# A change to a kernel

A Trainium2 kernel in Tile for eight cores. Each change is traced through the code before it is run; then its result is given, and at the end why.

## The inputs

From the reference program:

~~~python
D_MODEL = 1024
BATCH = 1
SEQ = 1024
DEPTH = 1
CHUNK = 64
D_MIX = D_MODEL
A_WIDTH = 512
A_GROUPS = 4
A_GROUP_DIM = A_WIDTH // A_GROUPS
A_BLOCK = 128
B_HEADS = 8
B_HEAD_DIM = 64
B_WIDTH = B_HEADS * B_HEAD_DIM
B_KV_DIM = B_HEAD_DIM
IDX_HEADS = 8
IDX_DIM = 64
TOPK_MAX = 256
Q_BLOCK = 128
NORM_EPS = 1e-6
NEG = -1e30
IN_SIZES = (A_WIDTH, A_WIDTH, A_WIDTH,
            B_WIDTH, B_KV_DIM, B_KV_DIM, B_WIDTH,
            IDX_HEADS * IDX_DIM, IDX_DIM, IDX_HEADS)
D_IN = 3272
kernel_name = "hybrid_sgu_dsa_chunk_causal_block"
_drawn_inputs = setup_float32
def setup_float32(seed: int = 0) -> dict:
    key = jax.random.key(0)
    ks = jax.random.split(key, 11)
    f32 = jnp.float32
    return {
        "x": jax.random.normal(ks[0], (BATCH, SEQ, D_MODEL), f32),
        "norm_gain": 1.0 + 0.02 * jax.random.normal(ks[1], (DEPTH, D_MODEL), f32),
        "w_in": jax.random.normal(ks[2], (DEPTH, D_MODEL, D_IN), f32) * D_MODEL ** -0.5,
        "sgu_norm_gain": 1.0 + 0.02 * jax.random.normal(ks[3], (DEPTH, A_WIDTH), f32),
        "sgu_w": jax.random.normal(ks[4], (DEPTH, A_GROUPS, A_BLOCK, A_BLOCK), f32) * A_BLOCK ** -0.5,
        "sgu_b": 1.0 + 0.1 * jax.random.normal(ks[5], (DEPTH, A_GROUPS, A_BLOCK), f32),
        "q_norm_gain": 1.0 + 0.02 * jax.random.normal(ks[6], (DEPTH, B_HEAD_DIM), f32),
        "k_norm_gain": 1.0 + 0.02 * jax.random.normal(ks[7], (DEPTH, B_HEAD_DIM), f32),
        "idx_k_norm_gain": 1.0 + 0.02 * jax.random.normal(ks[8], (DEPTH, IDX_DIM), f32),
        "branch_norm_gain": 1.0 + 0.02 * jax.random.normal(ks[9], (DEPTH, D_MIX), f32),
        "w_out": jax.random.normal(ks[10], (DEPTH, D_MIX, D_MODEL), f32) * D_MIX ** -0.5,
    }
def setup_float32(seed=0):
    import zlib
    import numpy as np
    out = dict(_drawn_inputs(seed))
    spreads = {}
    factors = {'sgu_norm_gain': 8.0,
     'sgu_b': 2.994,
     'q_norm_gain': 8.0,
     'k_norm_gain': 8.0,
     'branch_norm_gain': 5.554}
    for name, (base, spread) in spreads.items():
        noise = np.random.default_rng([zlib.crc32(name.encode()), seed]).standard_normal(out[name].shape)
        drawn = base * np.exp(spread * noise) if base else spread * noise
        out[name] = __import__('jax').numpy.asarray(drawn.astype(out[name].dtype))
    for name, factor in factors.items():
        out[name] = (out[name] * factor).astype(out[name].dtype)
    return out
def setup_inputs():
    return {k: jnp.asarray(v).astype(jnp.bfloat16) for k, v in setup_float32(0).items()}
~~~

## The kernel

This version passes the check below.

~~~python
import numpy as np
import ml_dtypes
from statistics import NormalDist
import concourse.bass as bass
from concourse import mybir
from concourse.libnrt import (
    TRN2_NUM_CORES_PER_NODE,
    PhysicalAddress,
    get_dma_mask_from_physical,
    logical_to_physical_core_id,
)
from concourse.kernels.custom_comms.mesh import (
    tile_mesh_allgather_device,
    tile_mesh_alltoall_device,
)
F32 = mybir.dt.float32
F32R = mybir.dt.float32r
BF = mybir.dt.bfloat16
F16 = mybir.dt.float16
ACTF = mybir.ActivationFunctionType
ALU = mybir.AluOpType
AX = mybir.AxisListType
GROUPS = [list(range(8))]
NEG = -1e30
EPS = 1e-6
TOPK = 256
CAPS = [0.5, 0.2, 0.1, 0.05, 0.025]
DAMP = [1.0, 0.8, 0.7, 0.6, 0.5]
AIM = 243.5
def input_shard_spec():
    return {}
def _tables():
    bf = ml_dtypes.bfloat16
    ident = np.eye(128, dtype=np.float32)
    p = np.arange(128)
    em = np.zeros((128, 8, 128), np.float32)
    for b in range(8):
        for q in range(16):
            for h in range(8):
                em[b * 16 + q, b, h * 16 + q] = 1.0
    z = np.zeros((128, 240), np.float32)
    z[p, 112 + p % 16] = 1.0
    cb = np.concatenate([em.reshape(128, 1024), z], 1).astype(bf)
    q1 = (p[:, None] % 16 == p[None, :] % 16).astype(np.float32)
    bm = (p[:, None, None] // 16 == np.arange(8)[None, :, None]).astype(np.float32)
    bm = np.broadcast_to(bm, (128, 8, 8)).reshape(128, 64)
    hm = (p[:, None, None] // 16 == np.arange(8)[None, None, :]).astype(np.float32)
    hm = np.broadcast_to(hm, (128, 8, 8)).reshape(128, 64)
    iota = np.broadcast_to(255.0 - np.arange(24, dtype=np.float32), (128, 24))
    cf = np.concatenate([q1, bm, hm, iota], 1).astype(np.float32)
    corr = np.zeros((8, 128, 128), np.float32)
    adm = np.zeros((8, 128, 1024), np.float32)
    rows = np.zeros((8, 128, 32), np.float32)
    alibi = np.zeros((8, 1, 128), np.float32)
    nd = NormalDist()
    keys = np.arange(1024)
    for c in range(8):
        for i in range(128):
            h, r = i // 16, i % 16
            corr[c, i] = -2.0 * 2.0 ** -(h + 1) * np.maximum(p - (16 * c + r), 0)
            b = i // 16
            tok = 128 * b + 16 * c + r
            n = (tok // 64 + 1) * 64
            adm[c, i] = np.where(keys < n, 0.0, NEG)
            nb = 128.0 * (b + 1)
            if n > TOPK:
                zq = nd.inv_cdf(1 - AIM / n)
                f = nd.pdf(zq)
                kk = 1.0 / (n * f)
                cap = 3e38
            else:
                zq, kk, cap = 0.0, 0.0, -1e29
            rows[c, i, 0] = zq
            rows[c, i, 2] = cap
            rows[c, i, 3] = 512.0 / min(512.0, nb)
            for k, v in enumerate(CAPS):
                kd = DAMP[k] * kk
                rows[c, i, 4 + k] = v + AIM * kd
                rows[c, i, 10 + k] = -v + AIM * kd
                rows[c, i, 16 + k] = AIM * kd
                rows[c, i, 22 + k] = kd
        alibi[c, 0] = 128 * c + p
    pc = np.concatenate([corr, adm], 2).astype(bf)
    return (cb, cf, pc, ident.astype(bf), rows, alibi.astype(np.float16),
            ident.astype(np.float16))
def kernel(tc, ins, outs):
    nc = tc.nc
    x = ins["x"][0]
    w = ins["w_in"][0]
    wo = ins["w_out"][0]
    out = outs[0][0]
    t_cb, t_cf, t_pc, t_id, t_rows, t_alibi, t_id16 = _tables()
    d_cb = nc.inline_tensor(t_cb, name="d_cb")
    d_cf = nc.inline_tensor(t_cf, name="d_cf")
    d_pc = nc.inline_tensor(t_pc, name="d_pc")
    d_id = nc.inline_tensor(t_id, name="d_id")
    d_rows = nc.inline_tensor(t_rows, name="d_rows")
    d_alibi = nc.inline_tensor(t_alibi, name="d_alibi")
    d_id16 = nc.inline_tensor(t_id16, name="d_id16")
    pid = nc.sync.partition_id()
    E = mybir.EngineType
    sb = tc.sbuf_pool(name="sb", bufs=1)
    wk = tc.sbuf_pool(name="wk", bufs=2)
    pp = tc.psum_pool(name="pp", bufs=2)
    order = tc.manual_schedule(engines={E.PE, E.Activation, E.DVE, E.Pool, E.SP})
    with sb as sb, wk as wk, pp as pp, order:
        def S(shape, dt, name):
            tag = {"ma": "vn", "ya": "vg", "sv": "qhl", "GT": "lob", "M": "QI"}.get(name, name)
            return sb.tile(shape, dt, name=name, tag=tag)
        def W(shape, dt, tag, bufs=2):
            return wk.tile(shape, dt, name=tag, tag=tag, bufs=bufs)
        def MM(shape, dt=F32):
            return pp.tile(shape, dt, name="mm", tag="mm", bufs=2)
        def SC(shape, dt=F32):
            return pp.tile(shape, dt, name="sc", tag="sc", bufs=2)
        def powm(out_ap, in_ap, n):
            nc.gpsimd.tensor_tensor(out_ap, in_ap, mh[:, 0:n], ALU.pow)
        def wtile(a, b, name):
            tag = {"w_uv": "big16", "w_iq": "w8a", "w_az": "w8a", "w_q": "w8b"}.get(name, name)
            return sb.tile([128, 8, b - a], BF, name=name, tag=tag)
        def wload(eng, a, b, name, t=None):
            if t is None:
                t = wtile(a, b, name)
            eng.dma_start(out=t[:], in_=w[:, a:b].rearrange("(k p) n -> p k n", p=128))
            return t
        def bload(eng, ap, n, name):
            t = S([128, n], BF, name)
            eng.dma_start(out=t[:], in_=ap.partition_broadcast(128))
            return t
        def core(t):
            return t[bass.ds(pid, 1), :, :].rearrange("o p n -> (o p) n")
        idt = S([128, 128], BF, "idt")
        nc.scalar.dma_start(out=idt[:], in_=d_id[:, :])
        ident = idt[:]
        ng = S([8, 128], BF, "ng")
        nc.scalar.dma_start(out=ng[:], in_=ins["norm_gain"][0].rearrange("(k p) -> k p", p=128))
        xs = S([128, 1024], BF, "xs")
        xv = x.rearrange("(b c r) d -> c b r d", b=8, c=8, r=16)
        nc.sync.dma_start(out=xs[:], in_=xv[bass.ds(pid, 1), :, :, :].rearrange("o b r d -> (o b) r d"))
        xb = S([128, 1024], BF, "xb")
        nc.sync.dma_start(out=xb[:], in_=x[bass.ds(pid * 128, 128), :])
        w_ik = wload(nc.sync, 3200, 3272, "w_ik")
        w_iq = wload(nc.sync, 2688, 3200, "w_iq")
        w_kv = wload(nc.sync, 2048, 2176, "w_kv")
        w_q = wload(nc.sync, 1536, 2048, "w_q")
        fill = S([128, 512], BF, "fill")
        nc.vector.memset(fill[:], 0.0)
        fps = pp.tile([128, 512], F32, name="fps", tag="acc1", bufs=1)
        def warm(n, cols=512):
            for _ in range(n):
                nc.tensor.matmul(fps[:, 0:cols], lhsT=fill[:, 0:128], rhs=fill[:, 0:cols], start=True, stop=True, skip_group_check=True)
        mh = S([128, 8], F32, "mh")
        nc.gpsimd.memset(mh[:], -0.5)
        one1 = S([128, 1], F32, "one1")
        nc.gpsimd.memset(one1[:], 1.0)
        one2 = S([128, 1], F32, "one2")
        nc.gpsimd.tensor_tensor(one2[:], one1[:], mh[:, 0:1], ALU.pow)
        gik = bload(nc.gpsimd, ins["idx_k_norm_gain"][0], 64, "gik")
        gk = bload(nc.gpsimd, ins["k_norm_gain"][0], 64, "gk")
        id16 = S([128, 128], F16, "id16")
        nc.gpsimd.dma_start(out=id16[:], in_=d_id16[:, :])
        gq = bload(nc.gpsimd, ins["q_norm_gain"][0], 64, "gq")
        cf = S([128, 280], F32, "cf")
        nc.gpsimd.dma_start(out=cf[:], in_=d_cf[:, :])
        Q1 = cf[:, 0:128]
        BM = cf[:, 128:192].rearrange("p (a b) -> p a b", a=8)
        HM = cf[:, 192:256].rearrange("p (a b) -> p a b", a=8)
        IO = cf[:, 256:280]
        cb = S([128, 1264], BF, "cb")
        nc.gpsimd.dma_start(out=cb[:], in_=d_cb[:, :])
        EM = cb[:, 0:1024].rearrange("p (b m) -> p b m", b=8)
        Z = cb[:, 1024:1264]
        sendk = S([128, 256], BF, "sendk")
        nc.gpsimd.memset(sendk[64:128, 128:256], 0.0)
        send = S([128, 192], BF, "send")
        nc.gpsimd.memset(send[64:128, 0:128], 0.0)
        QT = S([65, 8, 8, 16], F16, "QT")
        for h in range(8):
            nc.gpsimd.memset(QT[64:65, :, h, :], 2.0 ** -(h + 1))
        mixes = [S([128, 4, 8, 16], BF, "mix%d" % i) for i in range(2)]
        for mx in mixes:
            nc.gpsimd.memset(mx[:], 0.0)
        ones = S([128, 128], F32, "ones")
        nc.gpsimd.memset(ones[:], 1.0 / 128)
        onesr = S([128, 128], F32R, "onesr")
        nc.gpsimd.tensor_copy(onesr[:], ones[:])
        idr = S([128, 128], F32R, "idr")
        nc.gpsimd.tensor_copy(idr[:], ident)
        every = S([128, 8, 1024], BF, "every")
        gkq = S([128, 64], F32, "gkq")
        nc.gpsimd.tensor_tensor(gkq[:], gk[:], gq[:], ALU.mult)
        nc.gpsimd.memset(every[:].bitcast(F32), 0.0)
        nc.sync.dma_start(out=send[64:65, 0:128].bitcast(F16), in_=core(d_alibi))
        rowc = S([128, 32], F32, "rowc")
        nc.sync.dma_start(out=rowc[:], in_=core(d_rows))
        pc = S([128, 1152], BF, "pc")
        nc.sync.dma_start(out=pc[:], in_=core(d_pc))
        corr = pc[:, 0:128]
        admt = pc[:, 128:1152]
        warm(9)
        g8p = pp.tile([128, 8], BF, name="g8p", tag="acc0", bufs=1)
        nc.tensor.transpose(g8p[:], ng[:], idt[0:8, 0:8])
        g8 = S([128, 8], F32, "g8")
        nc.vector.tensor_copy(g8[:], g8p[:])
        junk = S([128, 1024], BF, "junk")
        def transposes(xt):
            ps = MM([128, 8, 128], BF)
            for k in range(8):
                nc.tensor.transpose(ps[:, k, :], xt[:, k * 128:(k + 1) * 128], ident)
            return ps
        def msq(xt, nm):
            ms = S([128, 1], F32, "ms" + nm)
            nc.scalar.activation(junk[:], xt[:], ACTF.Square, scale=1.0 / 32.0, accum_out=ms[:])
            return ms
        def e2of(ms, nm):
            e2 = S([128, 1], F32, "e2" + nm)
            nc.vector.tensor_scalar(e2[:], ms[:], EPS, EPS, ALU.add, ALU.mult)
            return e2
        def rstdof(ms, nm):
            mse = S([128, 1], F32, "mse" + nm)
            nc.gpsimd.tensor_scalar(mse[:], ms[:], EPS, 1.0, ALU.add, ALU.mult)
            rstd = S([128, 1], F32, "rstd" + nm)
            powm(rstd[:], mse[:], 1)
            return rstd
        his = S([128, 8, 128], BF, "his")
        los = S([128, 8, 128], BF, "los")
        hib = S([128, 8, 128], BF, "hib")
        lob = S([128, 8, 128], BF, "lob")
        pts = transposes(xs)
        mss = msq(xs, "s")
        prs = []
        for hf in range(2):
            hs = slice(4 * hf, 4 * hf + 4)
            pr = W([128, 4, 128], F32, "prod")
            nc.vector.tensor_tensor(pr[:], pts[:, hs, :], g8[:, hs].unsqueeze(2).to_broadcast([128, 4, 128]), ALU.mult)
            nc.scalar.copy(his[:, hs, :], pr[:])
            prs.append(pr)
        ptb = transposes(xb)
        for hf in range(2):
            hs = slice(4 * hf, 4 * hf + 4)
            nc.vector.tensor_tensor(los[:, hs, :], prs[hf][:], his[:, hs, :], ALU.subtract)
        prs = []
        for hf in range(2):
            hs = slice(4 * hf, 4 * hf + 4)
            pr = W([128, 4, 128], F32, "prod")
            nc.vector.tensor_tensor(pr[:], ptb[:, hs, :], g8[:, hs].unsqueeze(2).to_broadcast([128, 4, 128]), ALU.mult)
            nc.scalar.copy(hib[:, hs, :], pr[:])
            prs.append(pr)
        msb = msq(xb, "b")
        for hf in range(2):
            hs = slice(4 * hf, 4 * hf + 4)
            nc.vector.tensor_tensor(lob[:, hs, :], prs[hf][:], hib[:, hs, :], ALU.subtract)
        e2s = e2of(mss, "s")
        e2b = e2of(msb, "b")
        def proj(ps, srcs, wt, a, b, first=True, last=True):
            n = 8 * len(srcs)
            i = 0
            for t in srcs:
                for k in range(8):
                    nc.tensor.matmul(ps, lhsT=t[:, k, :], rhs=wt[:, k, a:b], start=(first and i == 0), stop=(last and i == n - 1))
                    i += 1
        warm(9)
        piw = pp.tile([128, 8], F32, name="piw", tag="acc0", bufs=1)
        proj(piw[:], [his, los], w_ik, 64, 72)
        wi = S([128, 8], F32, "wi")
        nc.vector.tensor_copy(wi[:], piw[:])
        wd = S([128, 8, 8], F32, "wd")
        nc.vector.tensor_tensor(wd[:], BM, wi[:].unsqueeze(1).to_broadcast([128, 8, 8]), ALU.mult)
        scq = SC([128, 1024])
        piq = scq[:, 0:512]
        proj(piq, [his], w_iq, 0, 512, last=False)
        sck = SC([128, 1024])
        pik = sck[:, 0:64]
        proj(pik, [hib, lob], w_ik, 0, 64)
        st6 = S([128, nc.vector.BN_STATS_DIM], F32, "st6")
        nc.vector.bn_stats(st6[:], pik)
        mv = S([128, nc.vector.BN_AGGR_DIM], F32, "mv")
        nc.vector.bn_aggr(mv[:], st6[:])
        vr = S([128, 1], F32, "vr")
        nc.vector.tensor_scalar(vr[:], mv[:, 1:2], e2b[:], None, ALU.add)
        rski = S([128, 1], F32, "rski")
        powm(rski[:], vr[:], 1)
        kig = S([128, 64], F32, "kig")
        nc.vector.scalar_tensor_tensor(kig[:], pik, mv[:, 0:1], gik[:], ALU.subtract, ALU.mult)
        pw = pp.tile([128, 8, 8], F32, name="pw", tag="acc0", bufs=1)
        nc.tensor.matmul(pw[:].rearrange("p a b -> p (a b)"), lhsT=Q1, rhs=wd[:].rearrange("p a b -> p (a b)"), start=True, stop=True)
        wm = S([128, 8, 8], F32, "wm")
        nc.vector.tensor_tensor(wm[:], pw[:], HM, ALU.mult)
        wq = S([128, 8], F32, "wq")
        nc.vector.tensor_reduce(wq[:], wm[:], AX.X, ALU.add)
        wsg_ = S([128, 8], F32, "wsgn")
        nc.scalar.activation(wsg_[:], wq[:], ACTF.Sign)
        kih = S([128, 2, 64], BF, "kih")
        nc.vector.tensor_scalar(kih[:], kig[:].unsqueeze(1).to_broadcast([128, 2, 64]), rski[:], None, ALU.mult)
        kil = S([128, 64], BF, "kil")
        nc.vector.scalar_tensor_tensor(kil[:], kig[:], rski[:], kih[:, 0, :], ALU.mult, ALU.subtract)
        proj(piq, [los], w_iq, 0, 512, first=False)
        pkt = pp.tile([128, 2, 128], BF, name="pkt", tag="acc0", bufs=1)
        nc.tensor.transpose(pkt[:, 0, :], kih[:].rearrange("p a d -> p (a d)"), ident)
        nc.tensor.transpose(pkt[0:64, 1, :], kil[:], ident)
        nc.vector.tensor_copy(sendk[:, 0:128], pkt[:, 0, :])
        nc.vector.tensor_copy(sendk[0:64, 128:256], pkt[0:64, 1, :])
        GK = S([128, 8, 256], BF, "GK")
        tile_mesh_allgather_device(tc, GK[:], sendk[:], "R p f -> S p R f", replica_groups=GROUPS, stream="gk")
        rstdb = rstdof(msb, "b")
        rstds = rstdof(mss, "s")
        wab = S([128, 8], F32, "wab")
        nc.vector.tensor_tensor(wab[:], wq[:], wsg_[:], ALU.mult)
        ES = S([128, 8, 128], F32R, "ES")
        def es(b):
            nc.gpsimd.tensor_scalar(ES[:, b, :], Z[:, 112 - 16 * b:240 - 16 * b], wsg_[:, b:b + 1], None, ALU.mult)
        es(0)
        pkv = sck[:, 512:640]
        proj(pkv, [hib, lob], w_kv, 0, 128)
        qhl = S([128, 8, 2, 64], BF, "qhl")
        piq3 = piq.rearrange("p (h d) -> p h d", h=8)
        nc.scalar.copy(qhl[:, :, 0, :], piq3)
        nc.vector.tensor_tensor(qhl[:, :, 1, :], piq3, qhl[:, :, 0, :], ALU.subtract)
        ssk = S([128, 1], F32, "ssk")
        nc.scalar.activation(junk[:, 0:64], pkv[:, 0:64], ACTF.Square, scale=0.125, accum_out=ssk[:])
        QI = S([128, 8, 8, 16], BF, "QI")
        for hf in range(2):
            pqt = MM([128, 4, 128], BF)
            for h in range(4):
                nc.tensor.transpose(pqt[:, h, :], qhl[:, 4 * hf + h, :, :].rearrange("p a d -> p (a d)"), ident)
            ev = nc.vector.tensor_copy if hf else nc.scalar.copy
            ev(QI[:, :, 4 * hf:4 * hf + 4, :], pqt[:].rearrange("p h (b q) -> p b h q", b=8))
        nc.scalar.activation(send[:, 128:192], pkv[:, 64:128], ACTF.Copy, scale=rstdb[:])
        vk = S([128, 1], F32, "vk")
        nc.vector.tensor_scalar(vk[:], ssk[:], e2b[:], None, ALU.add)
        rsk = S([128, 1], F32, "rsk")
        powm(rsk[:], vk[:], 1)
        pq = MM([128, 512])
        proj(pq[:], [his], w_q, 0, 512, last=False)
        k16 = S([128, 64], F16, "k16")
        nc.vector.scalar_tensor_tensor(k16[:], pkv[:, 0:64], rsk[:], gkq[:], ALU.mult, ALU.mult)
        pkT = MM([64, 128], F16)
        nc.tensor.transpose(pkT[:], k16[:], id16[:])
        nc.vector.tensor_copy(send[0:64, 0:128].bitcast(F16), pkT[:])
        G = S([128, 8, 192], BF, "G")
        tile_mesh_allgather_device(tc, G[:], send[:], "R p f -> S p R f", replica_groups=GROUPS, stream="kv")
        w_uv = wtile(0, 1024, "w_uv")
        w_o = S([128, 8, 1024], BF, "w_o")
        nc.gpsimd.tensor_copy(w_uv[0:1, 0, 0:1], send[0:1, 0:1])
        for b in range(1, 8):
            es(b)
        gbr = S([128, 1024], BF, "gbr")
        gsg = S([128, 512], BF, "gsg")
        wsg = S([128, 4, 128], BF, "wsg")
        bsg4 = S([4, 128], BF, "bsg4")
        wload(nc.sync, 0, 1024, "w_uv", w_uv)
        nc.sync.dma_start(out=wsg[:], in_=ins["sgu_w"][0].rearrange("g i j -> i g j"))
        nc.sync.dma_start(out=bsg4[:], in_=ins["sgu_b"][0])
        nc.sync.dma_start(out=gsg[:], in_=ins["sgu_norm_gain"][0].partition_broadcast(128))
        w_az = wload(nc.sync, 1024, 1536, "w_az")
        nc.sync.dma_start(out=gbr[:], in_=ins["branch_norm_gain"][0].partition_broadcast(128))
        units = [(b, 0, min(512, 128 * b + 128)) for b in range(8)] + [(b, 512, 128 * b - 384) for b in range(4, 8)]
        acc = [pp.tile([128, 512], F32, name="acc%d" % i, tag="acc%d" % i, bufs=1) for i in range(2)]
        pend = []
        def combine(b, c0, cw, R):
            nc.tensor.matmul(acc[c0 // 512][:, 0:cw], lhsT=ES[:, b, :], rhs=R[:, 0:cw],
                             start=(b == 0 and c0 == 0) or (b == 4 and c0 == 512), stop=(b == 7), skip_group_check=True)
        s = S([128, 1024], F32, "s")
        def stats():
            st = S([128, nc.vector.BN_STATS_DIM], F32, "sst")
            nc.vector.bn_stats(st[:], acc[0][:])
            sa = S([128, nc.vector.BN_AGGR_DIM], F32, "ssa")
            nc.vector.bn_aggr(sa[:], st[:])
            mu = S([128, 1], F32, "mu")
            nc.vector.tensor_tensor(mu[:], sa[:, 0:1], rowc[:, 3:4], ALU.mult)
            e2 = S([128, 1], F32, "se2")
            nc.vector.scalar_tensor_tensor(e2[:], sa[:, 0:1], sa[:, 0:1], sa[:, 1:2], ALU.mult, ALU.add)
            m2 = S([128, 1], F32, "m2")
            nc.vector.tensor_tensor(m2[:], mu[:], mu[:], ALU.mult)
            va = S([128, 1], F32, "va")
            nc.vector.scalar_tensor_tensor(va[:], e2[:], rowc[:, 3:4], m2[:], ALU.mult, ALU.subtract)
            va2 = S([128, 1], F32, "va2")
            nc.gpsimd.tensor_scalar(va2[:], va[:], 1e-30, 0.0, ALU.max, ALU.add)
            rs = S([128, 1], F32, "rs")
            powm(rs[:], va2[:], 1)
            return mu, rs
        lg = None
        for i, (b, c0, cw) in enumerate(units):
            lg = SC([128, 512]) if i % 3 else MM([128, 512])
            lgv = lg[:, 0:cw]
            R = W([128, 512], F32R, "R", bufs=5)
            j0, j1 = c0 // 128, (c0 + cw) // 128
            qb = QI[:, b, :, :].rearrange("p h q -> p (h q)")
            nc.tensor.matmul(lgv, lhsT=qb, rhs=GK[:, j0:j1, 0:128], start=True, stop=False)
            nc.tensor.matmul(lgv, lhsT=qb[0:64, :], rhs=GK[0:64, j0:j1, 128:256], start=False, stop=True)
            if i % 2 == 0 or i == 11:
                nc.scalar.activation(R[:, 0:cw], lgv, ACTF.Relu, scale=wab[:, b:b + 1])
            else:
                nc.vector.tensor_scalar(R[:, 0:cw], lgv, 0.0, wab[:, b:b + 1], ALU.max, ALU.mult)
            pend.append((b, c0, cw, R))
            if len(pend) > 2:
                combine(*pend.pop(0))
            if i == 10:
                mu, rs = stats()
                nc.vector.tensor_tensor(s[:, 0:512], acc[0][:], admt[:, 0:512], ALU.add)
        while pend:
            combine(*pend.pop(0))
        VV = S([128, 8, 2, 64], BF, "VV")
        nc.gpsimd.tensor_copy(VV[:], G[:, :, 128:192].unsqueeze(2).to_broadcast([128, 8, 2, 64]))
        nc.scalar.preload_act_table_set("gelu_apprx_tanh_and_others")
        pv = SC([128, 4, 128])
        proj(pv[:].rearrange("p g c -> p (g c)"), [hib], w_uv, 512, 1024)
        pb4 = MM([128, 4], BF)
        nc.tensor.transpose(pb4[:], bsg4[:], ident[0:4, 0:4])
        bsg = S([128, 4], F32, "bsg")
        nc.scalar.copy(bsg[:], pb4[:])
        pws = MM([128, 4, 128], BF)
        for g in range(4):
            nc.tensor.transpose(pws[:, g, :], wsg[:, g, :], ident)
        WT = S([128, 4, 128], BF, "WT")
        nc.scalar.copy(WT[:], pws[:])
        nc.gpsimd.memset(WT[64:128, :, 0:64], 0.0)
        vg = S([128, 4, 128], F32, "vg")
        vs = S([128, 8], F32, "vs")
        for g in range(4):
            nc.scalar.activation(vg[:, g, :], pv[:, g, :], ACTF.Gelu_apprx_tanh, scale=rstdb[:], accum_out=vs[:, g:g + 1])
        proj(pq[:], [los], w_q, 0, 512, first=False)
        for g in range(4):
            nc.scalar.activation(junk[:, 0:128], vg[:, g, :], ACTF.Square, accum_out=vs[:, 4 + g:5 + g])
        sq = W([128, 8, 64], F32, "sq", 1)
        pq3 = pq[:].rearrange("p (h d) -> p h d", h=8)
        nc.scalar.activation(sq[:], pq3, ACTF.Square, scale=0.125)
        pu = SC([128, 512])
        proj(pu[:], [hib], w_uv, 0, 512)
        w_bz = wload(nc.sync, 2176, 2688, "w_bz")
        nc.sync.dma_start(out=w_o[:], in_=wo.rearrange("(k p) n -> p k n", p=128))
        ug = S([128, 512], F32, "ug")
        nc.scalar.activation(ug[:], pu[:], ACTF.Gelu_apprx_tanh, scale=rstdb[:])
        vs2 = S([128, 8], F32, "vs2")
        nc.gpsimd.tensor_scalar(vs2[:], vs[:], 1.0 / 128, 0.0, ALU.mult, ALU.add)
        vmm = S([128, 4], F32, "vmm")
        nc.gpsimd.tensor_tensor(vmm[:], vs2[:, 0:4], vs2[:, 0:4], ALU.mult)
        vvv = S([128, 4], F32, "vvv")
        nc.gpsimd.tensor_tensor(vvv[:], vs2[:, 4:8], vmm[:], ALU.subtract)
        vve = S([128, 4], F32, "vve")
        nc.gpsimd.tensor_scalar(vve[:], vvv[:], 0.0, EPS, ALU.max, ALU.add)
        vrs = S([128, 4], F32, "vrs")
        powm(vrs[:], vve[:], 4)
        vmr = S([128, 4], F32, "vmr")
        nc.gpsimd.tensor_tensor(vmr[:], vs2[:, 0:4], vrs[:], ALU.mult)
        vmn = S([128, 4], F32, "vmn")
        nc.gpsimd.tensor_scalar(vmn[:], vmr[:], -1.0, 0.0, ALU.mult, ALU.add)
        pza = SC([128, 512])
        proj(pza[:], [hib], w_az, 0, 512)
        nc.vector.tensor_tensor(s[:, 512:1024], acc[1][:], admt[:, 512:1024], ALU.add)
        s16 = S([128, 1024], F16, "s16")
        nit = len(CAPS)
        th = S([128, 8], F32, "th")
        nc.vector.scalar_tensor_tensor(th[:, 0:1], mu[:], rs[:], rowc[:, 0:1], ALU.mult, ALU.add)
        nc.vector.tensor_scalar(s16[:], s[:], rs[:], -60000.0, ALU.mult, ALU.max)
        thm = S([128, 8], F32, "thm")
        cnt = S([128, 8], F32, "cnt")
        stp = S([128, 8], F32, "stp")
        GE = S([128, 1024], BF, "GE")
        ssq = S([128, 8], F32, "ssq")
        vq = S([128, 8], F32, "vq")
        rsq = S([128, 8], F32, "rsq")
        q16 = S([128, 8, 64], F16, "q16")
        for i in range(nit + 1):
            cur = th[:, i:i + 1]
            nc.vector.tensor_scalar(GE[:], s16[:], cur, None, ALU.is_ge, ALU.add, accum_out=cnt[:, i:i + 1])
            if i == nit:
                break
            nc.vector.tensor_scalar(thm[:, i:i + 1], cur, rowc[:, 16 + i:17 + i], None, ALU.subtract)
            nc.vector.tensor_scalar(stp[:, i:i + 1], cnt[:, i:i + 1], rowc[:, 22 + i:23 + i], rowc[:, 4 + i:5 + i], ALU.mult, ALU.min)
            nc.vector.scalar_tensor_tensor(th[:, i + 1:i + 2], stp[:, i:i + 1], rowc[:, 10 + i:11 + i], thm[:, i:i + 1], ALU.max, ALU.add)
            if i == 3:
                nc.vector.tensor_reduce(ssq[:], sq[:], AX.X, ALU.add)
                nc.vector.tensor_scalar(vq[:], ssq[:], e2s[:], 64.0, ALU.add, ALU.mult)
                powm(rsq[:], vq[:], 8)
        nc.vector.tensor_tensor(q16[:], pq3, rsq[:].unsqueeze(2).to_broadcast([128, 8, 64]), ALU.mult)
        pzb = SC([128, 512])
        proj(pzb[:], [his], w_bz, 0, 512)
        pQT = MM([64, 8, 128], F16)
        for h in range(8):
            nc.tensor.transpose(pQT[:, h, :], q16[:, h, :], id16[:])
        vn = S([128, 4, 128], F32, "vn")
        vb = S([128, 4, 128], BF, "vb")
        sv = S([128, 4, 128], F32, "sv")
        ya = S([128, 4, 128], F32, "ya")
        ssy = S([128, 4], F32, "ssy")
        sye = S([128, 4], F32, "sye")
        yrs = S([128, 4], F32, "yrs")
        ma = S([128, 4, 128], F32, "ma")
        mab = S([128, 4, 128], BF, "mab")
        sza = S([128, 512], F32, "sza")
        szb = S([128, 512], F32, "szb")
        zga = S([128, 512], F32, "zga")
        zgb = S([128, 512], BF, "zgb")
        def fl(t, hf):
            return t[:, 2 * hf:2 * hf + 2, :].rearrange("p g c -> p (g c)")
        def a_vn(hf):
            for g in (2 * hf, 2 * hf + 1):
                nc.scalar.activation(vn[:, g, :], vg[:, g, :], ACTF.Identity, scale=vrs[:, g:g + 1], bias=vmn[:, g:g + 1])
            nc.gpsimd.tensor_tensor(fl(vb, hf), fl(vn, hf), gsg[:, 256 * hf:256 * hf + 256], ALU.mult)
        def a_sg(hf):
            psg = MM([128, 2, 128])
            for k in range(2):
                nc.tensor.matmul(psg[:, k, :], lhsT=WT[:, 2 * hf + k, :], rhs=vb[:, 2 * hf + k, :], start=True, stop=True)
            for k in range(2):
                g = 2 * hf + k
                nc.scalar.activation(sv[:, g, :], psg[:, k, :], ACTF.Identity, bias=bsg[:, g:g + 1])
            nc.gpsimd.tensor_tensor(fl(ya, hf), ug[:, 256 * hf:256 * hf + 256], fl(sv, hf), ALU.mult)
        def a_rms(hf):
            gs = slice(2 * hf, 2 * hf + 2)
            for g in (2 * hf, 2 * hf + 1):
                nc.scalar.activation(junk[:, 0:128], ya[:, g, :], ACTF.Square, scale=128.0 ** -0.5, accum_out=ssy[:, g:g + 1])
            nc.gpsimd.tensor_tensor(fl(ma, hf), fl(ya, hf), zga[:, 256 * hf:256 * hf + 256], ALU.mult)
            nc.gpsimd.tensor_scalar(sye[:, gs], ssy[:, gs], EPS, 1.0, ALU.add, ALU.mult)
            powm(yrs[:, gs], sye[:, gs], 2)
        def a_mab(hf):
            gs = slice(2 * hf, 2 * hf + 2)
            nc.gpsimd.tensor_tensor(mab[:, gs, :], ma[:, gs, :], yrs[:, gs].unsqueeze(2).to_broadcast([128, 2, 128]), ALU.mult)
        den = S([128, 8], F32, "den")
        d2 = S([128, 8], F32R, "d2")
        nmx = S([128, 8], F32, "nmx")
        ob = S([128, 1024], BF, "ob")
        chunk = {0: 0, 1: 0, 2: 2, 3: 2, 4: 4, 5: 4, 6: 4, 7: 4}
        M = S([128, 1024], BF, "M")
        obank = {}
        tiles = {}
        def filler(ps, nf, cols=512):
            for _ in range(nf):
                nc.tensor.matmul(ps[:, 0:cols], lhsT=fill[:, 0:128], rhs=fill[:, 0:cols], start=True, stop=True, skip_group_check=True)
        def scores(b, ps, msk):
            n = 128 * (b + 1)
            qb = QT[:, b, :, :].rearrange("p h q -> p (h q)")
            for c0 in range(0, n, 512):
                cw = min(512, n - c0)
                j0, j1 = c0 // 128, (c0 + cw) // 128
                nc.tensor.matmul(ps[:, c0:c0 + cw], lhsT=qb, rhs=G[0:65, j0:j1, 0:128].bitcast(F16), start=True, stop=False, skip_group_check=True)
                if c0 + cw == n:
                    nc.tensor.matmul(ps[:, n - 128:n], lhsT=ident, rhs=corr, start=False, stop=False, skip_group_check=True)
                nc.tensor.matmul(ps[:, c0:c0 + cw], lhsT=EM[:, b, :], rhs=msk[:, c0:c0 + cw], start=False, stop=True, skip_group_check=True)
            tiles[b] = ps
        def soft(b):
            n = 128 * (b + 1)
            ps = tiles[b]
            nc.vector.tensor_reduce(nmx[:, b:b + 1], ps[:, 0:n], AX.X, ALU.max, negate=True)
            P = W([128, 1024], BF, "P", bufs=3)
            nc.scalar.activation(P[:, 0:n], ps[:, 0:n], ACTF.Exp, bias=nmx[:, b:b + 1], accum_out=den[:, b:b + 1])
            tiles[b] = P
        def turn(b, evac):
            P = tiles[b]
            pT = MM([128, 8, 128], BF)
            for j in range(b + 1):
                nc.tensor.transpose(pT[:, j, :], P[:, 128 * j:128 * j + 128], ident)
            PT = W([128, 8, 128], BF, "PT", bufs=3)
            evac(PT[:, 0:b + 1, :], pT[:, 0:b + 1, :])
            tiles[b] = PT
        def values(b):
            PT = tiles[b]
            c = chunk[b]
            if c not in obank:
                obank[c] = pp.tile([128, 4, 128], F32, name="o%d" % c, tag="acc%d" % (c == 4), bufs=1)
            o = obank[c][:, b - c, :]
            for j in range(b + 1):
                nc.tensor.matmul(o, lhsT=VV[:, j, :, :].rearrange("p a d -> p (a d)"), rhs=PT[:, j, :], start=(j == 0), stop=(j == b), skip_group_check=True)
        norms = {}
        def norm_a(b0, nb):
            bs = slice(b0, b0 + nb)
            o = obank[b0][:, 0:nb, :]
            nc.vector.scalar_tensor_tensor(d2[:, bs], den[:, bs], EPS * 128, den[:, bs], ALU.mult, ALU.mult)
            osq = W([128, 4, 128], F32R, "osq")
            nc.scalar.activation(osq[:, 0:nb, :], o, ACTF.Square)
            og = W([128, 4, 4, 16], F32, "og")
            ov = o.rearrange("p b (h e q) -> p h e b q", e=2, q=16)
            for e in range(2):
                r = slice(64 * e, 64 * e + 64)
                nc.vector.tensor_tensor(og[r, :, 0:nb, :], ov[r, :, e, :, :], GT[r, :, bs, :], ALU.mult)
            norms[b0] = (osq, og)
        def norm_b(b0, nb, mix):
            bs = slice(b0, b0 + nb)
            osq, og = norms[b0]
            pn = MM([128, 4, 128])
            nc.tensor.matmul(pn[:, 0:nb, :], lhsT=onesr[:], rhs=osq[:, 0:nb, :], start=True, stop=False, skip_group_check=True)
            for k in range(nb):
                b = b0 + k
                nc.tensor.matmul(pn[:, k, :], lhsT=d2[:, b:b + 1].to_broadcast([128, 128]), rhs=idr[:], start=False, stop=(k == nb - 1), skip_group_check=True)
            lnr = W([128, 4, 128], F32, "lnr")
            nc.scalar.activation(lnr[:, 0:nb, :], pn[:, 0:nb, :], ACTF.Ln)
            rT = W([128, 4, 128], F32, "rT")
            nc.scalar.activation(rT[:, 0:nb, :], lnr[:, 0:nb, :], ACTF.Exp, scale=-0.5)
            rv = rT[:, 0:nb, :].rearrange("p b (h e q) -> p h e b q", e=2, q=16)
            for e in range(2):
                r = slice(64 * e, 64 * e + 64)
                nc.vector.tensor_tensor(mix[r, :, bs, :], og[r, :, 0:nb, :], rv[r, :, e, :, :], ALU.mult)
        def base(i):
            nc.tensor.matmul(po[i][:], lhsT=ident, rhs=xs[:, 512 * i:512 * i + 512], start=True, stop=False, skip_group_check=True)
            for g in range(4):
                nc.tensor.matmul(po[i][:], lhsT=maL[:, g, :, :].rearrange("p r q -> p (r q)"), rhs=w_o[:, g, 512 * i:512 * i + 512], start=False, stop=False, skip_group_check=True)
        def project(mix):
            for i in range(2):
                for g in range(4):
                    nc.tensor.matmul(po[i][:], lhsT=mix[:, g, :, :].rearrange("p b q -> p (b q)"), rhs=w_o[:, 4 + g, 512 * i:512 * i + 512], start=False, stop=(g == 3), skip_group_check=True)
        def emit(b0, nb):
            rows = slice(16 * b0, 16 * (b0 + nb))
            nc.vector.tensor_copy(ob[rows, 0:512], po[0][rows, :])
            nc.scalar.copy(ob[rows, 512:1024], po[1][rows, :])
        ovw = out.rearrange("(b c r) d -> b r c d", b=8, c=8, r=16)
        def store(b, eng):
            eng.dma_start(out=ovw[b], in_=every[16 * b:16 * b + 16, :, :])
        V, A = nc.vector.tensor_copy, nc.scalar.copy
        a_vn(0)
        a_vn(1)
        nc.scalar.activation(sza[:], pza[:], ACTF.Silu, scale=rstdb[:])
        nc.scalar.activation(szb[:], pzb[:], ACTF.Silu, scale=rstds[:])
        nc.gpsimd.tensor_tensor(zga[:], sza[:], gbr[:, 0:512], ALU.mult)
        nc.gpsimd.tensor_tensor(zgb[:], szb[:], gbr[:, 512:1024], ALU.mult)
        for hf in range(2):
            nc.scalar.copy(QT[0:64, :, 4 * hf:4 * hf + 4, :], pQT[:, 4 * hf:4 * hf + 4, :].rearrange("p h (b q) -> p b h q", b=8))
        nc.scalar.preload_act_table_set("natural_log_exp_and_others")
        fp2 = pp.tile([128, 512], F32, name="fp2", tag="acc0", bufs=1)
        filler(fp2, 7)
        s01 = pp.tile([128, 512], F32, name="s01", tag="acc1", bufs=1)
        scores(0, s01[:, 0:128], admt)
        scores(1, s01[:, 128:384], admt)
        a_sg(0)
        a_sg(1)
        filler(fp2, 3)
        s2 = S([128, 1024], F32, "s2")
        nc.vector.scalar_tensor_tensor(s2[:], GE[:], NEG, s[:], ALU.mult, ALU.add)
        cand = S([128, 64], F32, "cand")
        s2v = s2[:].rearrange("p (k e) -> p e k", e=8)
        for e in range(8):
            nc.vector.max(cand[:, 8 * e:8 * e + 8], s2v[:, e, :])
        v24 = S([128, 24], F32, "v24")
        for k in range(3):
            nc.vector.max(v24[:, 8 * k:8 * k + 8], cand[:])
            if k < 2:
                nxt = S([128, 64], F32, "cand%d" % k)
                nc.vector.match_replace(nxt[:], v24[:, 8 * k:8 * k + 8], cand[:], NEG)
                cand = nxt
                nc.vector.tensor_reduce(nmx[:, k:k + 1], tiles[k], AX.X, ALU.max, negate=True)
        for b in (0, 1):
            n = 128 * (b + 1)
            P = W([128, 1024], BF, "P", bufs=3)
            nc.scalar.activation(P[:, 0:n], tiles[b], ACTF.Exp, bias=nmx[:, b:b + 1], accum_out=den[:, b:b + 1])
            tiles[b] = P
        cc = S([128, 1], F32, "cc")
        nc.vector.tensor_scalar(cc[:], cnt[:, nit:nit + 1], 232.0, 255.0, ALU.max, ALU.min)
        j24 = S([128, 24], F32, "j24")
        tf = S([128, 1], F32, "tf")
        nc.vector.scalar_tensor_tensor(j24[:], IO, cc[:], v24[:], ALU.is_equal, ALU.mult, accum_out=tf[:])
        tf2 = S([128, 1], F32, "tf2")
        nc.vector.tensor_tensor(tf2[:], tf[:], rowc[:, 2:3], ALU.min)
        nc.vector.tensor_scalar(M[:], s[:], tf2[:], NEG, ALU.is_lt, ALU.mult)
        pgz = MM([128, 4, 128], BF)
        for g in range(4):
            nc.tensor.transpose(pgz[:, g, :], zgb[:, g * 128:(g + 1) * 128], ident)
        GT = S([128, 4, 8, 16], F32, "GT")
        nc.scalar.copy(GT[:].rearrange("p h b q -> p h (b q)"), pgz[:])
        filler(fp2, 2)
        pT = MM([128, 8, 128], BF)
        nc.tensor.transpose(pT[:, 0, :], tiles[0][:, 0:128], ident)
        for j in range(2):
            nc.tensor.transpose(pT[:, 1 + j, :], tiles[1][:, 128 * j:128 * j + 128], ident)
        PT = W([128, 8, 128], BF, "PT", bufs=3)
        nc.scalar.copy(PT[:, 0:3, :], pT[:, 0:3, :])
        tiles[0] = PT
        tiles[1] = PT[:, 1:3, :]
        a_rms(0)
        a_rms(1)
        a_mab(0)
        a_mab(1)
        fp3 = SC([128, 512])
        filler(fp3, 1)
        scores(7, SC([128, 1024]), M)
        soft(7)
        scores(6, SC([128, 1024]), M)
        values(0)
        values(1)
        pma = MM([128, 4, 128], BF)
        for g in range(4):
            nc.tensor.transpose(pma[:, g, :], mab[:, g, :], ident)
        maT = S([128, 8, 64], BF, "maT")
        nc.scalar.copy(maT[:].rearrange("p s (g q) -> p s g q", g=4), pma[:].rearrange("p g (s q) -> p s g q", s=8))
        maG = S([128, 8, 64], BF, "maG")
        tile_mesh_alltoall_device(tc, maG[:], maT[:], replica_groups=GROUPS)
        maL = S([128, 4, 8, 16], BF, "maL")
        nc.gpsimd.tensor_copy(maL[:], maG[:].rearrange("p r (g q) -> p g r q", g=4))
        soft(6)
        turn(7, V)
        scores(5, SC([128, 1024]), M)
        soft(5)
        values(7)
        norm_a(0, 2)
        turn(6, V)
        scores(4, SC([128, 1024]), M)
        soft(4)
        values(6)
        norm_b(0, 2, mixes[0])
        turn(5, V)
        scores(3, SC([128, 1024]), M)
        soft(3)
        values(5)
        turn(4, V)
        scores(2, MM([128, 512]), M)
        soft(2)
        values(4)
        norm_a(4, 4)
        po = [SC([128, 512])]
        base(0)
        turn(3, V)
        norm_b(4, 4, mixes[0])
        values(3)
        turn(2, V)
        values(2)
        norm_a(2, 2)
        po.append(SC([128, 512]))
        base(1)
        norm_b(2, 2, mixes[1])
        project(mixes[0])
        emit(4, 4)
        emit(0, 2)
        project(mixes[1])
        emit(2, 2)
        parts = [slice(64, 128), slice(0, 32), slice(32, 64)]
        with tc.collective(replica_groups=GROUPS, shared_outs=[every[:]], sems=3, stream="out") as cc:
            for arm in tc.SwitchCoreId([E.Pool], n=2 * TRN2_NUM_CORES_PER_NODE):
                rank = arm.logical % 8
                first = arm.logical - rank
                phys = [logical_to_physical_core_id(first + r, arm.node_id_4, trn_type="TRN2") for r in range(8)]
                masks = [get_dma_mask_from_physical(p, phys[0]) for p in phys]
                dst = PhysicalAddress.from_phys(phys[0], node_id=arm.node_id_4)
                for k, rows in enumerate(parts):
                    cc.remote_dma(every[rows, rank, :], ob[rows, :], remote_sem=cc.sems[k],
                                  pid=dst.pnc, routing_id=dst.rid, dma_engine_mask=masks[rank])
                if rank == 0:
                    for k, rows in enumerate(parts):
                        cc.wait_inc(cc.sems[k], sum(bin(m).count("1") for m in masks), acquire=[every[rows, :, :]])
        for b in (4, 5, 6, 7, 0, 1):
            store(b, nc.sync)
        store(2, nc.sync)
        store(3, nc.scalar)
~~~

## The check

Each version is built for the chip and then run in the instruction-level simulator with its race detector on. The run must end, and the outputs must be finite and agree with the reference within bounds. A version can fail by a data race, a semaphore race, a deadlock, NaN or inf, wrong values, a read of memory that it has not written, or a refusal by the build. The simulator fills memory that was never written with NaN and refuses most reads of bytes that still belong to an earlier tile. Tile gives a tile its slot at its first write; tiles of one tag take their slots in the order in which the code first writes them, while other ready work may be reordered; a deadlock over slots is found when the kernel is built.

## Change 1, to the kernel above

~~~diff
--- before.py
+++ after.py
@@ -506,16 +506,16 @@
                 g = 2 * hf + k
                 nc.scalar.activation(sv[:, g, :], psg[:, k, :], ACTF.Identity, bias=bsg[:, g:g + 1])
             nc.gpsimd.tensor_tensor(fl(ya, hf), ug[:, 256 * hf:256 * hf + 256], fl(sv, hf), ALU.mult)
-        def a_rms(hf):
-            gs = slice(2 * hf, 2 * hf + 2)
-            for g in (2 * hf, 2 * hf + 1):
+        def a_rms():
+            for g in range(4):
                 nc.scalar.activation(junk[:, 0:128], ya[:, g, :], ACTF.Square, scale=128.0 ** -0.5, accum_out=ssy[:, g:g + 1])
-            nc.gpsimd.tensor_tensor(fl(ma, hf), fl(ya, hf), zga[:, 256 * hf:256 * hf + 256], ALU.mult)
-            nc.gpsimd.tensor_scalar(sye[:, gs], ssy[:, gs], EPS, 1.0, ALU.add, ALU.mult)
-            powm(yrs[:, gs], sye[:, gs], 2)
-        def a_mab(hf):
-            gs = slice(2 * hf, 2 * hf + 2)
-            nc.gpsimd.tensor_tensor(mab[:, gs, :], ma[:, gs, :], yrs[:, gs].unsqueeze(2).to_broadcast([128, 2, 128]), ALU.mult)
+            for hf in range(2):
+                nc.gpsimd.tensor_tensor(fl(ma, hf), fl(ya, hf), zga[:, 256 * hf:256 * hf + 256], ALU.mult)
+            nc.gpsimd.tensor_scalar(sye[:], ssy[:], EPS, 1.0, ALU.add, ALU.mult)
+            powm(yrs[:], sye[:], 4)
+            for hf in range(2):
+                gs = slice(2 * hf, 2 * hf + 2)
+                nc.gpsimd.tensor_tensor(mab[:, gs, :], ma[:, gs, :], yrs[:, gs].unsqueeze(2).to_broadcast([128, 2, 128]), ALU.mult)
         den = S([128, 8], F32, "den")
         d2 = S([128, 8], F32R, "d2")
         nmx = S([128, 8], F32, "nmx")
@@ -538,20 +538,22 @@
                     nc.tensor.matmul(ps[:, n - 128:n], lhsT=ident, rhs=corr, start=False, stop=False, skip_group_check=True)
                 nc.tensor.matmul(ps[:, c0:c0 + cw], lhsT=EM[:, b, :], rhs=msk[:, c0:c0 + cw], start=False, stop=True, skip_group_check=True)
             tiles[b] = ps
-        def soft(b):
+        def red(b):
+            nc.vector.tensor_reduce(nmx[:, b:b + 1], tiles[b][:, 0:128 * (b + 1)], AX.X, ALU.max, negate=True)
+        def ex(b):
             n = 128 * (b + 1)
-            ps = tiles[b]
-            nc.vector.tensor_reduce(nmx[:, b:b + 1], ps[:, 0:n], AX.X, ALU.max, negate=True)
-            P = W([128, 1024], BF, "P", bufs=3)
-            nc.scalar.activation(P[:, 0:n], ps[:, 0:n], ACTF.Exp, bias=nmx[:, b:b + 1], accum_out=den[:, b:b + 1])
+            P = W([128, 1024], BF, "P", bufs=4)
+            nc.scalar.activation(P[:, 0:n], tiles[b][:, 0:n], ACTF.Exp, bias=nmx[:, b:b + 1], accum_out=den[:, b:b + 1])
             tiles[b] = P
-        def turn(b, evac):
+        def turn(b):
             P = tiles[b]
             pT = MM([128, 8, 128], BF)
             for j in range(b + 1):
                 nc.tensor.transpose(pT[:, j, :], P[:, 128 * j:128 * j + 128], ident)
+            tiles[b] = pT
+        def evac(b, f):
             PT = W([128, 8, 128], BF, "PT", bufs=3)
-            evac(PT[:, 0:b + 1, :], pT[:, 0:b + 1, :])
+            f(PT[:, 0:b + 1, :], tiles[b][:, 0:b + 1, :])
             tiles[b] = PT
         def values(b):
             PT = tiles[b]
@@ -562,34 +564,38 @@
             for j in range(b + 1):
                 nc.tensor.matmul(o, lhsT=VV[:, j, :, :].rearrange("p a d -> p (a d)"), rhs=PT[:, j, :], start=(j == 0), stop=(j == b), skip_group_check=True)
         norms = {}
-        def norm_a(b0, nb):
+        def n_sq(b0, nb):
+            osq = W([128, 4, 128], F32R, "osq")
+            nc.scalar.activation(osq[:, 0:nb, :], obank[b0][:, 0:nb, :], ACTF.Square)
+            norms[b0] = [osq]
+        def n_og(b0, nb):
             bs = slice(b0, b0 + nb)
-            o = obank[b0][:, 0:nb, :]
             nc.vector.scalar_tensor_tensor(d2[:, bs], den[:, bs], EPS * 128, den[:, bs], ALU.mult, ALU.mult)
-            osq = W([128, 4, 128], F32R, "osq")
-            nc.scalar.activation(osq[:, 0:nb, :], o, ACTF.Square)
             og = W([128, 4, 4, 16], F32, "og")
-            ov = o.rearrange("p b (h e q) -> p h e b q", e=2, q=16)
+            ov = obank[b0][:, 0:nb, :].rearrange("p b (h e q) -> p h e b q", e=2, q=16)
             for e in range(2):
                 r = slice(64 * e, 64 * e + 64)
                 nc.vector.tensor_tensor(og[r, :, 0:nb, :], ov[r, :, e, :, :], GT[r, :, bs, :], ALU.mult)
-            norms[b0] = (osq, og)
-        def norm_b(b0, nb, mix):
-            bs = slice(b0, b0 + nb)
-            osq, og = norms[b0]
+            norms[b0].append(og)
+        def n_pe(b0, nb):
             pn = MM([128, 4, 128])
-            nc.tensor.matmul(pn[:, 0:nb, :], lhsT=onesr[:], rhs=osq[:, 0:nb, :], start=True, stop=False, skip_group_check=True)
+            nc.tensor.matmul(pn[:, 0:nb, :], lhsT=onesr[:], rhs=norms[b0][0][:, 0:nb, :], start=True, stop=False, skip_group_check=True)
             for k in range(nb):
                 b = b0 + k
                 nc.tensor.matmul(pn[:, k, :], lhsT=d2[:, b:b + 1].to_broadcast([128, 128]), rhs=idr[:], start=False, stop=(k == nb - 1), skip_group_check=True)
+            norms[b0].append(pn)
+        def n_act(b0, nb):
             lnr = W([128, 4, 128], F32, "lnr")
-            nc.scalar.activation(lnr[:, 0:nb, :], pn[:, 0:nb, :], ACTF.Ln)
+            nc.scalar.activation(lnr[:, 0:nb, :], norms[b0][2][:, 0:nb, :], ACTF.Ln)
             rT = W([128, 4, 128], F32, "rT")
             nc.scalar.activation(rT[:, 0:nb, :], lnr[:, 0:nb, :], ACTF.Exp, scale=-0.5)
-            rv = rT[:, 0:nb, :].rearrange("p b (h e q) -> p h e b q", e=2, q=16)
+            norms[b0].append(rT)
+        def n_mix(b0, nb, mix):
+            bs = slice(b0, b0 + nb)
+            rv = norms[b0][3][:, 0:nb, :].rearrange("p b (h e q) -> p h e b q", e=2, q=16)
             for e in range(2):
                 r = slice(64 * e, 64 * e + 64)
-                nc.vector.tensor_tensor(mix[r, :, bs, :], og[r, :, 0:nb, :], rv[r, :, e, :, :], ALU.mult)
+                nc.vector.tensor_tensor(mix[r, :, bs, :], norms[b0][1][r, :, 0:nb, :], rv[r, :, e, :, :], ALU.mult)
         def base(i):
             nc.tensor.matmul(po[i][:], lhsT=ident, rhs=xs[:, 512 * i:512 * i + 512], start=True, stop=False, skip_group_check=True)
             for g in range(4):
@@ -598,8 +604,7 @@
             for i in range(2):
                 for g in range(4):
                     nc.tensor.matmul(po[i][:], lhsT=mix[:, g, :, :].rearrange("p b q -> p (b q)"), rhs=w_o[:, 4 + g, 512 * i:512 * i + 512], start=False, stop=(g == 3), skip_group_check=True)
-        def emit(b0, nb):
-            rows = slice(16 * b0, 16 * (b0 + nb))
+        def emit(rows):
             nc.vector.tensor_copy(ob[rows, 0:512], po[0][rows, :])
             nc.scalar.copy(ob[rows, 512:1024], po[1][rows, :])
         ovw = out.rearrange("(b c r) d -> b r c d", b=8, c=8, r=16)
@@ -639,7 +644,7 @@
                 nc.vector.tensor_reduce(nmx[:, k:k + 1], tiles[k], AX.X, ALU.max, negate=True)
         for b in (0, 1):
             n = 128 * (b + 1)
-            P = W([128, 1024], BF, "P", bufs=3)
+            P = W([128, 1024], BF, "P", bufs=4)
             nc.scalar.activation(P[:, 0:n], tiles[b], ACTF.Exp, bias=nmx[:, b:b + 1], accum_out=den[:, b:b + 1])
             tiles[b] = P
         cc = S([128, 1], F32, "cc")
@@ -653,28 +658,33 @@
         pgz = MM([128, 4, 128], BF)
         for g in range(4):
             nc.tensor.transpose(pgz[:, g, :], zgb[:, g * 128:(g + 1) * 128], ident)
-        GT = S([128, 4, 8, 16], F32, "GT")
-        nc.scalar.copy(GT[:].rearrange("p h b q -> p h (b q)"), pgz[:])
         filler(fp2, 2)
         pT = MM([128, 8, 128], BF)
         nc.tensor.transpose(pT[:, 0, :], tiles[0][:, 0:128], ident)
         for j in range(2):
             nc.tensor.transpose(pT[:, 1 + j, :], tiles[1][:, 128 * j:128 * j + 128], ident)
+        a_rms()
         PT = W([128, 8, 128], BF, "PT", bufs=3)
         nc.scalar.copy(PT[:, 0:3, :], pT[:, 0:3, :])
         tiles[0] = PT
         tiles[1] = PT[:, 1:3, :]
-        a_rms(0)
-        a_rms(1)
-        a_mab(0)
-        a_mab(1)
+        GT = S([128, 4, 8, 16], F32, "GT")
+        nc.scalar.copy(GT[:].rearrange("p h b q -> p h (b q)"), pgz[:])
         fp3 = SC([128, 512])
         filler(fp3, 1)
         scores(7, SC([128, 1024]), M)
-        soft(7)
         scores(6, SC([128, 1024]), M)
+        red(7)
+        red(6)
         values(0)
         values(1)
+        ex(7)
+        ex(6)
+        n_sq(0, 2)
+        n_og(0, 2)
+        filler(MM([128, 512]), 3)
+        turn(7)
+        evac(7, V)
         pma = MM([128, 4, 128], BF)
         for g in range(4):
             nc.tensor.transpose(pma[:, g, :], mab[:, g, :], ident)
@@ -684,42 +694,55 @@
         tile_mesh_alltoall_device(tc, maG[:], maT[:], replica_groups=GROUPS)
         maL = S([128, 4, 8, 16], BF, "maL")
         nc.gpsimd.tensor_copy(maL[:], maG[:].rearrange("p r (g q) -> p g r q", g=4))
-        soft(6)
-        turn(7, V)
         scores(5, SC([128, 1024]), M)
-        soft(5)
+        scores(4, SC([128, 1024]), M)
+        red(5)
+        red(4)
+        turn(6)
+        evac(6, V)
         values(7)
-        norm_a(0, 2)
-        turn(6, V)
-        scores(4, SC([128, 1024]), M)
-        soft(4)
+        ex(5)
+        ex(4)
+        scores(3, SC([128, 1024]), M)
         values(6)
-        norm_b(0, 2, mixes[0])
-        turn(5, V)
-        scores(3, SC([128, 1024]), M)
-        soft(3)
+        n_pe(0, 2)
+        red(3)
+        scores(2, SC([128, 512]), M)
+        red(2)
+        turn(5)
+        evac(5, V)
+        ex(3)
+        n_act(0, 2)
+        turn(4)
+        evac(4, V)
+        ex(2)
         values(5)
-        turn(4, V)
-        scores(2, MM([128, 512]), M)
-        soft(2)
         values(4)
-        norm_a(4, 4)
+        n_sq(4, 4)
+        turn(3)
+        evac(3, V)
+        turn(2)
+        evac(2, V)
+        n_og(4, 4)
         po = [SC([128, 512])]
         base(0)
-        turn(3, V)
-        norm_b(4, 4, mixes[0])
         values(3)
-        turn(2, V)
         values(2)
-        norm_a(2, 2)
+        n_pe(4, 4)
+        n_sq(2, 2)
+        n_act(4, 4)
+        n_og(2, 2)
+        n_mix(0, 2, mixes[0])
+        n_mix(4, 4, mixes[0])
+        n_pe(2, 2)
+        n_act(2, 2)
         po.append(SC([128, 512]))
         base(1)
-        norm_b(2, 2, mixes[1])
         project(mixes[0])
-        emit(4, 4)
-        emit(0, 2)
+        n_mix(2, 2, mixes[1])
+        emit(slice(0, 128))
         project(mixes[1])
-        emit(2, 2)
+        emit(slice(32, 64))
         parts = [slice(64, 128), slice(0, 32), slice(32, 64)]
         with tc.collective(replica_groups=GROUPS, shared_outs=[every[:]], sems=3, stream="out") as cc:
             for arm in tc.SwitchCoreId([E.Pool], n=2 * TRN2_NUM_CORES_PER_NODE):
~~~

### Trace

1. The diff, hunk by hunk.
   - `a_rms` loses its argument: four `Square` into `ssy`, two `ma` products, one `sye`, one `powm(..., 4)`, two `mab` products.
   - `soft` splits into `red` (DVE) and `ex` (ACT); tag `P` goes to `bufs=4`, in the `b in (0, 1)` loop too.
   - `turn` splits into `turn` (PE, into an `mm` tile) and `evac` (into `PT`).
   - `norm_a`/`norm_b` become `n_sq`, `n_og`, `n_pe`, `n_act`, `n_mix`, passing `osq, og, pn, rT` through the list `norms[b0]`.
   - `emit` takes a row slice.
   - `GT` is written after `PT` and `a_rms`.
   - The tail is reordered: scores in pairs, `scores(2)` from tag `sc`, a filler in `mm`, and the three norm groups interleaved.

2. `a_rms`. `sye[:]` is [128,4], `powm(yrs[:], sye[:], 4)` reads `mh[:, 0:4]` of 8 columns, and all four `ssy` columns are written by the loop above it. Every Pool operand is SBUF. `ya` and `zga` are whole by then. `mab` is read by the `pma` transposes much later. Nothing is left unwritten.

3. Space. `P` grows by 2048 bytes per partition. Summing the `sb` tags with 32-byte padding: constants, `every`, `pc` and `junk` up to `g8` give 57280; the hi/lo tiles and the small tiles up to `kil` bring 66976; `GK`, `ES`, `qhl`, `QI` and `G` bring 82720; `big16` and `w_o` bring 115488; the remaining tiles to `maL` bring 166912. The `wk` tags are `prod` 4096, `R` 10240, `sq` 2048, `P` 8192, `PT` 6144, `osq` 4096, `og` 2048, `lnr` 4096 and `rT` 4096, which is 45056. The total is 211968 bytes. The Trainium skill's SBUF page puts the usable size at about 208 KiB. About 1 KiB is left, so the printed tiles fit; small allocations by the helpers are not printed.

4. Tag `sc`, two slots of two banks. Do the paired scores starve? `fp3` has no reader. `scores(7)` and `scores(6)` hold both slots. `scores(5)` needs `red(7)` and `ex(7)`, both earlier in the code; `scores(4)` needs `red(6)` and `ex(6)`, also earlier. `scores(3)` follows `ex(5)`, `ex(4)`. `scores(2)` asks for [128,512], uses 384 columns, and takes the other of those slots. `po[0]` follows `ex(3)` and `po[1]` follows `ex(2)`. Each release stands before the demand.

5. Tag `mm`, two slots. `pgz` and `pT` are live until `GT` and `PT` are copied on ACT. The filler takes one, `turn(7)` the other, `pma` follows the filler, `turn(6)` follows `evac(7, V)`, and `n_pe(0, 2)` follows the `maT` copy. `turn(5)` follows `evac(6)`. `turn(4)` needs `pn` of group 0 released, and `n_act(0, 2)` stands just above it, with its PE input already issued. `turn(3)` and `turn(2)` follow `evac(5)` and `evac(4)`; `n_pe(4, 4)` and `n_pe(2, 2)` follow `evac(3)` and `evac(2)`. No cycle here.

6. Tag `P`, four slots: P0, P1, P7, P6, then P5 after P0 was transposed, P4 after P1, P3 after `turn(7)`, P2 after `turn(6)`. Tag `PT`, three slots: PT01, PT7, PT6; PT5 after `values(0)`/`values(1)`; PT4 after `values(7)`; PT3 after `values(6)`; PT2 after `values(5)`, which PE issues before `turn(2)`. All in order.

7. Accumulator banks. `o0` (acc0) is read by `n_sq(0, 2)` and `n_og(0, 2)` before `values(3)` and `values(2)` need `o2` on acc0; `o4` on acc1 was preceded by `s01`, read by the first exps. The order is sound.

8. Norm lists. `norms[0]` grows as [osq, og, pn, rT], in the order `n_sq`, `n_og`, `n_pe`, `n_act`; the indices 0, 1, 2, 3 match. Group 4 runs `n_sq, n_og, n_pe, n_act`. Group 2 runs `n_sq, n_og, n_pe, n_act`. Every index finds its tile.

9. The norm tags, from `W`, whose default is `bufs=2`. `osq`: groups 0, 4, 2; the third needs group 0's `osq` freed by `n_pe(0, 2)`, which is long past. `lnr`: each is consumed by the next ACT instruction. `rT`: the third, in `n_act(2, 2)`, needs `n_mix(0, 2, mixes[0])`, which stands before it and is on another engine. These three close.

10. `og` is `W([128, 4, 4, 16], F32, "og")`, two slots. Does its third writer come after a release? First tile: `n_og(0, 2)`. Second: `n_og(4, 4)`. Third: `n_og(2, 2)`. The only reader of an `og` is `n_mix`. The code order on DVE is `n_og(0, 2)`, `n_og(4, 4)`, `n_og(2, 2)`, `n_mix(0, 2, mixes[0])`, `n_mix(4, 4, mixes[0])`. At the third write, group 0's and group 4's tiles both still have their reader ahead of them. Sharing cannot help: two slots, two live tiles.

11. Could `n_mix(0, 2)` move ahead? It does not depend on `n_og(2, 2)`: its `rT` comes from `n_act(0, 2)`, issued earlier. If the DVE stream were freely reordered, the cycle would open. But the kernel runs under `tc.manual_schedule(engines={E.PE, E.Activation, E.DVE, E.Pool, E.SP})`, and DVE is in that set, so its queue holds the written order. The Trainium skill's PSUM page states that the VectorE queue is strict FIFO, so the hardware does not pass the blocked instruction either. `n_og(2, 2)` waits for a slot that only a later DVE instruction frees.

12. Did the old code have this? There `norm_a(0,2)`, `norm_b(0,2)`, `norm_a(4,4)`, `norm_b(4,4)`, `norm_a(2,2)` ran in turn, so at most one earlier `og` was live. The split removed that spacing.

13. `emit(slice(0, 128))` copies all rows of both `po` tiles after `project(mixes[0])`; rows 32 to 63 are provisional and rewritten by `emit(slice(32, 64))`. `mixes[0]` is zeroed there, so they are finite. The send of rows 32 to 63 reads `ob` after the second copy.

14. Weighing. The slot cycle on `og` is fixed by the written DVE order and appears on every schedule that keeps it; the build would find it. The remaining margin for a pass is a scheduler that hoists `n_mix(0, 2)`, and the tight space total is a lesser risk. The forecast is a deadlock over the slots of `og`.

Verdict before the run: it deadlocks (chance of passing: 8 in 100).

### Result

The version deadlocked.

~~~text
concourse.bass_interp.DeadlockException: Deadlock detected!
Tile og_979 (needed by I-980, InstTensorTensor from kernel.py::578) is waiting for a slot of tag 'og' (without tag= or offset=, a tile's tag is its name) of pool 'wk' (bufs=2); all of that tag's slots are held by og_804, og_949.
Tile rT_992 (needed by I-993, InstActivation from kernel.py::591) is waiting for a slot of tag 'rT' (without tag= or offset=, a tile's tag is its name) of pool 'wk' (bufs=2); all of that tag's slots are held by rT_910, rT_976.
If the tiles on a line above must be live at the same time, raise bufs= for their tag or give some of them another tag.
Core 0, ins I-981, InstTensorTensor from kernel.py::578 deadlocked waiting for instruction I-980, InstTensorTensor from kernel.py::578 to start in instruction I-981
Core 0, ins I-982, InstTensorTensor from kernel.py::598 deadlocked waiting for instruction I-981, InstTensorTensor from kernel.py::578 to start in instruction I-982
Core 0, ins I-983, InstTensorTensor from kernel.py::598 deadlocked waiting for instruction I-982, InstTensorTensor from kernel.py::598 to start in instruction I-983
Core 0, ins I-984, InstTensorTensor from kernel.py::598 deadlocked waiting for instruction I-983, InstTensorTensor from kernel.py::598 to start in instruction I-984
Core 0, ins I-1000, InstMatmult from kernel.py::606 deadlocked waiting for instruction I-985, InstTensorTensor from kernel.py::598 to complete in instruction I-1000
Core 0, ins I-1000, InstMatmult from kernel.py::606 deadlocked waiting for instruction I-982, InstTensorTensor from kernel.py::598 to complete in instruction I-1000
Core 0, ins I-1001, InstMatmult from kernel.py::606 deadlocked wa
~~~

## Trying a fix

Steps 10 and 11 found it: `og_979`, the write of `n_og(2, 2)`, waits for `og_804` and `og_949`. `rT_992` waits behind the same stuck `n_mix(0, 2, mixes[0])`. The repair puts that call before `n_og(2, 2)`; a third slot needs 1024 bytes, about all that step 3 found left.

~~~diff
--- before.py
+++ after.py
@@ -732,6 +732,6 @@
         n_sq(2, 2)
         n_act(4, 4)
+        n_mix(0, 2, mixes[0])
         n_og(2, 2)
-        n_mix(0, 2, mixes[0])
         n_mix(4, 4, mixes[0])
         n_pe(2, 2)
~~~

`n_mix(0, 2, mixes[0])` needs only group 0's `og` and `rT`, both written earlier, so it runs and frees one slot of each tag for group 2. No allocation grows, and the `mm`, `sc`, `P` and `PT` orders recounted from the code close. What remains is a second fault hidden by the first, in the tail or in `emit(slice(0, 128))`; this seems a small risk. Chance of passing: 91 in 100.

The patched version passed the check.

The pass confirms that putting `n_mix(0, 2, mixes[0])` before `n_og(2, 2)` cures the fault for the check; the patched version was not run on a chip. Every split helper of the change stays. What is given up is `n_og(2, 2)` standing ahead of that `n_mix` on DVE. The mix could also stand earlier, anywhere after `n_act(0, 2)`. The third slot that the try weighed was not run.

## Why change 1 failed

A tile's slot is free only after its last access, read or write, and under `tc.manual_schedule` with `E.DVE` in the set the DVE queue keeps the written order. A write may therefore not wait for a slot that only a later instruction of its own queue frees.

Before the change, `norm_b(0, 2, mixes[0])` and `norm_b(4, 4, mixes[0])` both preceded `norm_a(2, 2)`, so both earlier `og` tiles had been read.

On a chip. The build stops while the instructions are being ordered, so no program exists and nothing reaches a chip.

The trace in hindsight. The forecast was right, and by the true cause: step 10 counted the live `og` tiles against the slots, and step 11 showed that nothing would move `n_mix(0, 2, mixes[0])` forward.

Step 9 is false in "These three close": `rT` does not. The `n_mix` that should release it does stand earlier in the code, but on DVE it is queued behind the blocked `n_og(2, 2)`. Step 9 noted another engine without tracing what that engine was stuck on.

Step 3's `wk` sizes do sum to 45056 bytes, and with its `sb` total they give 211968. It left the helpers' allocations open, and the patched version, which passed with the same printed tiles, settles that doubt.

To carry over. When a helper is split and its pieces interleaved under a fixed engine order, list for each tag the writes and last reads in that order, and check that no write needs a slot freed only by a later instruction on the same queue, or by an instruction on another queue that itself waits for that write; then follow that stall into the other tags whose release waits behind it.
